# A change to a kernel

A Trainium2 kernel in raw Bass. Each change is traced through the code before it is run; then its result is given, and at the end why.

## The inputs

From the reference program:

~~~python
D_MODEL = 1024
BATCH = 1
SEQ = 256
DEPTH = 2
N_MIXERS = 2
D_PLE = 256
D_FF = 2816
RMS_EPS = 1e-6
SSD_EXPAND = 2
SSD_D_INNER = SSD_EXPAND * D_MODEL
SSD_HEAD_DIM = 64
SSD_HEADS = SSD_D_INNER // SSD_HEAD_DIM
SSD_GROUPS = 8
SSD_D_STATE = 128
SSD_CONV = 5
SSD_CHUNK = 128
SSD_BC = SSD_GROUPS * SSD_D_STATE
SSD_CONV_DIM = SSD_D_INNER + 4 * SSD_BC
SSD_IN_DIM = SSD_D_INNER + SSD_CONV_DIM + 2 * SSD_HEADS
GRID_W = 64
NA_HEAD_DIM = 64
NA_HEADS = D_MODEL // NA_HEAD_DIM
NA_WIN_ROWS = 8
NA_WIN_COLS = 16
NA_QBLOCK_COLS = 16
NA_KBLOCK_COLS = NA_QBLOCK_COLS + NA_WIN_COLS
NA_RPB_ROWS = 2 * NA_WIN_ROWS - 1
NA_RPB_COLS = 2 * NA_WIN_COLS - 1
N_SSD_LAYERS = (DEPTH + 1) // 2
N_NA_LAYERS = DEPTH // 2
DEPTH_2 = 1
HEAD_DIM = 64
N_HEADS_SB = 8
N_HEADS_FOX = 8
N_HEADS_MOBA = 8
BRANCH_WIDTH = 8 * HEAD_DIM
N_BRANCH = 3
D_FF_2 = 4 * D_MODEL
Q_BLOCK = 128
MOBA_BLOCK = 256
MOBA_TOPK = 3
MOBA_Q_CHUNK = 32
NEG_INF = -1e30
FORGET_BIAS_INIT = 2.0
def setup_inputs(seed=0):
    out = dict(first_inputs(seed))
    for name, value in second_inputs(seed + 1).items():
        if name != "x":
            out[name + "_2"] = value
    return out
def setup_inputs(seed=0):
    import zlib
    import numpy as np
    out = dict(_drawn_inputs(seed))
    spreads = {}
    factors = {'ffn1_norm': 4.668,
     'ffn2_norm': 7.13,
     'ple_norm': 27.648,
     'ple_post_norm': 21.557,
     'ssd_d': 7.285,
     'ssd_norm': 4.05,
     'na_q_norm': 24.889,
     'na_k_norm': 28.426,
     'na_rpb': 64.0,
     'norm_mix_2': 7.272,
     'norm_mlp_2': 17.704,
     'norm_final_2': 7.432,
     'b_forget_2': 2.8}
    for name, (base, spread) in spreads.items():
        noise = np.random.default_rng([zlib.crc32(name.encode()), seed]).standard_normal(out[name].shape)
        drawn = base * np.exp(spread * noise) if base else spread * noise
        out[name] = __import__('jax').numpy.asarray(drawn.astype(out[name].dtype))
    for name, factor in factors.items():
        out[name] = (out[name] * factor).astype(out[name].dtype)
    return out
~~~

## The kernel

This version passes the check below. Parts that the changes do not touch are left out, as marked.

~~~python
from contextlib import ExitStack
import numpy as np
import concourse.bass as bass
from concourse import mybir
F32 = mybir.dt.float32
F32R = mybir.dt.float32r
ALU = mybir.AluOpType
ACT = mybir.ActivationFunctionType
AX = mybir.AxisListType.X
P = 128
D = 1024
EPS = 1e-6
BIG = 1e30
NRAW, NSPL = 4, 3
TILE = 2048
C_ID, C_U, C_LO, C_SU, C_SL, C_NLO = (128 * i for i in range(6))
C_REL = 768
C_CM = C_REL + 384
C_NA = C_CM + 128
C_ONE = C_NA + 64
C_NEG = C_ONE + 1
C_HALF = C_NEG + 1
NCST = C_HALF + 2
NORMS = ["ffn1_norm", "mix_norm", "ffn2_norm", "ple_norm"]
PR_N = 0
PR_MIX2, PR_MLP2 = 64, 72
PR_SSD = 80
PR_CW = 96
PR_CB = PR_CW + 240
PR_QN = PR_CB + 48
PR_KN = PR_QN + 1
NPRM = PR_KN + 1
# ... lines 33 to 53 left out
class Queue:
    def __init__(self, name):
        self.name, self.items, self.count = name, [], 0
    def __call__(self, fn, *waits, inc=True):
        self.items.append((fn, [w for w in waits if w is not None], inc))
        if inc:
            self.count += 1
        return (self.name, self.count)
    def emit(self, eng, sems):
        met = {}
        for fn, waits, inc in self.items:
            for name, value in waits:
                if met.get(name, 0) < value:
                    eng.wait_ge(sems[name], value)
                    met[name] = value
            done = fn()
            if inc:
                done.then_inc(sems[self.name], 1)
def program(nc, dr, mem, banks, order):
    T, V, A, G = Queue("T"), Queue("V"), Queue("A"), Queue("G")
    S, AD = Queue("S"), A
    sems_used = {}
    found = []
    def mm(out, lhsT, rhs, *w, start, stop, inc=False, skip=False):
        return T(lambda: nc.tensor.matmul(out, lhsT, rhs, start=start, stop=stop, skip_group_check=skip), *w, inc=inc)
    def tr(out, in_, *w, inc=False):
        return T(lambda: nc.tensor.transpose(out, in_, ident), *w, inc=inc)
    def act(out, in_, func, *w, **kw):
        return A(lambda: nc.scalar.activation(out, in_, func, **kw), *w)
    def tt(q, out, a, b, op, *w):
        e = nc.vector if q is V else nc.gpsimd
        return q(lambda: e.tensor_tensor(out, a, b, op), *w)
    def ts(q, out, a, s1, s2, op0, op1, *w):
        e = nc.vector if q is V else nc.gpsimd
        if op1 is None:
            return q(lambda: e.tensor_scalar(out, a, s1, None, op0), *w)
        return q(lambda: e.tensor_scalar(out, a, s1, s2, op0, op1), *w)
    def stt(out, a, s, b, op0, op1, *w):
        return V(lambda: nc.vector.scalar_tensor_tensor(out, a, s, b, op0, op1), *w)
    def f(x):
        return x.bitcast(F32)
    def dma(q, name, out, in_, *w):
        e = nc.sync if q is S else nc.scalar if q is A else nc.gpsimd
        sems_used[name] = sems_used.get(name, 0) + 16
        q(lambda: e.dma_start(out, in_).then_inc(dr["sems"][name], 16), *w, inc=False)
        return (name, sems_used[name])
    cst, prm, hwb = mem["cst"], mem["prm"], mem["hwb"]
# ... lines 101 to 107 left out
    U, LO = cst[:, C_U:C_U + P], cst[:, C_LO:C_LO + P]
    SU, SL, NLO = cst[:, C_SU:C_SU + P], cst[:, C_SL:C_SL + P], cst[:, C_NLO:C_NLO + P]
    bf = [[] for _ in range(8)]
    class Rot:
        def __init__(self, *ids):
            self.ids, self.i, self.held = ids, 0, set()
        def get(self):
            b = self.ids[self.i % len(self.ids)]
            self.i += 1
            return b
        def take(self):
            b = self.get()
            while b in self.held:
                b = self.get()
            self.held.add(b)
            return b
        def give(self, b, *toks):
            bf[b] = list(toks)
            self.held.discard(b)
# ... lines 127 to 136 left out
    class Stream:
        def __init__(self):
            self.taken = self.split_n = self.dma_n = 0
            self.landed, self.hi_t, self.lo_t, self.rel = {}, {}, {}, {}
            self.pool_lo = False
        def load(self, n):
            if order is None or n >= len(order):
                return
            pieces, a, b = order[n]
            slot = mem["raw"][:, n % NRAW, 0:a * b].rearrange("p (a b) -> p a b", a=a)
            w = [self.hi_t[n - NRAW], self.lo_t[n - NRAW]] if n >= NRAW else []
            c = 0
            for src in pieces:
                wd = src.shape[2]
                tok = dma(S, f"d_w{n % NRAW}", slot[:, :, c:c + wd], src, *w)
                c += wd
            self.landed[n] = tok
        def split(self, n):
            pieces, a, b = order[n]
            raw = mem["raw"][:, n % NRAW, 0:a * b]
            hi, lo = mem["whi"][:, n % NSPL, 0:a * b], mem["wlo"][:, n % NSPL, 0:a * b]
            free = self.rel.get(n - NSPL)
            self.hi_t[n] = act(hi, raw, ACT.Identity, self.landed[n], free)
            self.lo_t[n] = tt(G if self.pool_lo else V, lo, raw, f(hi), ALU.subtract, self.hi_t[n], free)
            self.load(n + NRAW)
        def take(self, pieces, a, b, hold=False):
            n = self.taken
            self.taken += 1
            if order is None:
                found.append((pieces, a, b))
                n = 0
                v = lambda m: mem[m][:, 0, 0:a * b].rearrange("p (a b) -> p a b", a=a)
                return n, v("whi"), v("wlo"), []
            self.ahead(n + NSPL - hold)
            v = lambda m: mem[m][:, n % NSPL, 0:a * b].rearrange("p (a b) -> p a b", a=a)
            return n, v("whi"), v("wlo"), [self.hi_t[n], self.lo_t[n]]
        def ahead(self, n):
            while order is not None and self.split_n < min(n, len(order)):
                self.split(self.split_n)
                self.split_n += 1
        def done(self, n, tok):
            self.rel[n] = tok
    W = Stream()
    def wsrc(w, k0, nk, c0, nc_):
        return w[k0 * P:(k0 + nk) * P, c0:c0 + nc_].rearrange("(k p) c -> p k c", p=P)
    def featmajor(out, hi, lo, j, rhi, rlo, nk, *w):
        for k in range(nk):
            wk = list(w) if k == 0 else []
            mm(out, hi[:, k, j:j + P], rhi[:, k, :], *wk, start=k == 0, stop=False)
            mm(out, hi[:, k, j:j + P], rlo[:, k, :], start=False, stop=False)
            last = mm(out, lo[:, k, j:j + P], rhi[:, k, :], start=False, stop=k == nk - 1, inc=k == nk - 1)
        return last
    def featmajor_first(outs, hi, lo, rhi, rlo, nk, xw, *w):
        begun = set()
        for k in range(nk):
            for j, (b, out, bw) in enumerate(outs):
                wk = (list(w) if k + j == 0 else []) + (list(bw) if k == 0 else []) + ([xw[k][0]] if j == 0 else [])
                mm(out, hi[:, k, j * P:j * P + P], rhi[:, k, :], *wk, start=b not in begun, stop=False, skip=True)
                begun.add(b)
                mm(out, lo[:, k, j * P:j * P + P], rhi[:, k, :], start=False, stop=False, skip=True)
        toks = []
        for j, (b, out, bw) in enumerate(outs):
            for k in range(nk):
                t = mm(out, hi[:, k, j * P:j * P + P], rlo[:, k, :], xw[k][1], start=False, stop=k == nk - 1, inc=k == nk - 1, skip=True)
            toks.append(t)
        return toks
    def tokmajor(outs, hi, lo, xhi, xlo, k0, nk, first, final, *w, xw=None, ends=None):
        last = None
        if ends is not None:
            for t in range(2):
                a = 0
                for c, o in enumerate(outs[t]):
                    z = a + o.shape[1]
                    for k in range(nk):
# ... lines 211 to 215 left out
                        last = mm(o, xl, hi[:, k, a:z], xw[k][1] if xw else None, start=False, stop=final and e, inc=e)
                    ends[t].append(last)
                    a = z
            return last
        order_kt = [(k, t) for k in range(nk) for t in range(2)]
        for i, (k, t) in enumerate(order_kt):
# ... lines 222 to 227 left out
            if xw is not None:
                wk.append(xw[k][0])
                wl.append(xw[k][1])
            s0 = first and k == 0
            s1 = final and k == nk - 1
# ... lines 233 to 243 left out
    class Residual:
        def __init__(self):
            self.tok, self.sq = [[None] * 2 for _ in range(2)], [None] * 2
        def put(self, t, c, tok):
            self.tok[t][c] = tok
            k = slice(c * 512, (c + 1) * 512)
            self.sq[t] = act(xn[:, t, k], h[:, t, k], ACT.Square, tok, xnfree[0], scale=1.0 / 32, accum_out=ss[:, 2 * t + c:2 * t + c + 1])
            if t == 0 and c == 1:
                self.rstd(0)
        def rstd(self, t):
            if t == 0 and self.sq[0] is None:
                return self.r0
            b = ts(V, ms[:, t:t + 1], ss[:, 2 * t:2 * t + 1], ss[:, 2 * t + 1:2 * t + 2], EPS, ALU.add, ALU.add, self.sq[t])
            r = tt(G, rs[:, t:t + 1], ms[:, t:t + 1], half[:, t:t + 1], ALU.pow, b, cin)
            if t == 0:
                self.r0, self.sq[0] = r, None
            return r
    def parts(b, hi, lo, k0, gcol, *w):
        bank = banks[b]
        src = [bank[:, j * 256:j * 256 + 256] for j in range(2)]
        g, e1 = [prm[:, gcol + j:gcol + j + 1] for j in range(2)], []
        for j in range(2):
            e1.append(act(hi[:, k0 + j, :], src[j], ACT.Identity, *w, scale=g[j]))
        toks = []
        for j in range(2):
            e2 = stt(lo[:, k0 + j, :], src[j], g[j], f(hi[:, k0 + j, :]), ALU.mult, ALU.subtract, e1[1])
            toks.append([e1[j], e2])
        bf[b] = [e2]
        return toks
    def norm_T(h_tok, gcol, hT_free, bs=(4, 5, 6, 7), ahead=0):
# ... lines 274 to 285 left out
        for i, b in enumerate(bs):
            toks += parts(b, hThi, hTlo, 2 * i, gcol + 2 * i, last[b], pin, hT_free)
        xnfree[0] = last[bs[3]]
        return toks
# ... lines 290 to 296 left out
    def residual(ends, scalar, h_tok, base=4, *w):
        out = Residual()
        for t in range(2):
            for c in range(2):
                o, k = banks[base + 2 * t + c], slice(c * 512, (c + 1) * 512)
                e = stt(h[:, t, k], o, scalar[t] if isinstance(scalar, list) else scalar, h[:, t, k], ALU.mult, ALU.add,
                        ends[t][c], h_tok.tok[t][c], *w)
                bf[base + 2 * t + c] = [e]
                out.put(t, c, e)
        return out
    def ffn(h_tok, gcol, w_up, w_down, chunks, gated, after=None, ahead=0):
        xw = norm_T(h_tok, gcol, hT_free[0], (0, 1, 2, 3) if after else (4, 5, 6, 7), ahead)
        aft = after() if after else None
        rot = Rot(0, 1, 2, 3)
        act_tok = {}
        nf = w_down.shape[0]
        for c in range(chunks + 1):
            if c < chunks:
# ... lines 315 to 318 left out
                for half_ in range(2):
# ... lines 320 to 322 left out
                    for j in range(2):
                        b, q = (bs[j], half_) if gated else (bs[half_], j)
                        outs.append((b, banks[b][:, q * 256:q * 256 + 256], bf[b] if q == 0 else []))
                    if c + half_ == 0:
                        pe[0, 0], pe[0, 1] = featmajor_first(outs, hi, lo, hThi, hTlo, 8, xw, *w)
# ... lines 328 to 333 left out
                if gated:
                    for j in range(2):
# ... lines 336 to 342 left out
                        fa_free[i] = e3
                        act_tok[c].append([e2, e3])
                else:
                    for j in range(2):
# ... lines 347 to 356 left out
            if c >= 1:
                p = c - 1
                wid = 1 if gated else 2
                for q in range(wid):
                    fin_ = p == chunks - 1 and q == wid - 1
                    n, hi, lo, w = W.take([wsrc(w_down, (p * wid + q) * 2, 2, 0, D)], 2, D, fin_)
                    if gated:
                        sl = (nchunk[0] - (2 if c < chunks else 1)) % 3
                        xh, xl = aThi[:, sl, :, :], aTlo[:, sl, :, :]
                    else:
                        xh, xl = mem["a4hi"][:, p % 2, 2 * q:2 * q + 2, :], mem["a4lo"][:, p % 2, 2 * q:2 * q + 2, :]
# ... lines 368 to 370 left out
                    W.done(n, last)
                aT_free[sl if gated else ("m", p % 2)] = aT_free["last"] = last
        return residual(ends, 0.5 if gated else 1.0, h_tok), aft
    def ple_first(i, free, row_free, base):
        pT, pThi, pTlo, pp, row = (mem[x] for x in (f"pT{i}", f"pThi{i}", f"pTlo{i}", "pp", "row"))
# ... lines 376 to 384 left out
        def after():
            sp, mp, rp = st[:, 8:12], st[:, 12:14], st[:, 14:16]
            for t in range(2):
                for c in range(2):
                    o = pp[:, t, c * 512:(c + 1) * 512]
                    a = act(o, outs[t][c], ACT.Square, last, scale=1.0 / 32, accum_out=sp[:, 2 * t + c:2 * t + c + 1])
                    b = tt(V, o, outs[t][c], row[:, c * 512:(c + 1) * 512], ALU.mult, a, lr)
                    bf[base + 2 * t + c] = [b]
                m = ts(V, mp[:, t:t + 1], sp[:, 2 * t:2 * t + 1], sp[:, 2 * t + 1:2 * t + 2], EPS, ALU.add, ALU.add, a)
                r = tt(G, rp[:, t:t + 1], mp[:, t:t + 1], half[:, t:t + 1], ALU.pow, m)
            return b, r
        return after
    def ple_second(i, h_tok, first):
# ... lines 398 to 401 left out
        for c in range(2):
# ... lines 403 to 410 left out
            for t in range(2):
                o = sg[:, t, c * 512:(c + 1) * 512]
                e0 = act(o, outs[t][c], ACT.Sigmoid, ends[t][0])
                bf[4 + 2 * t + c] = [e0]
                e1 = stt(o, o, rp[:, t:t + 1], pp[:, t, c * 512:(c + 1) * 512], ALU.mult, ALU.mult, e0, *first)
                e2 = tt(V, h[:, t, c * 512:(c + 1) * 512], h[:, t, c * 512:(c + 1) * 512], o, ALU.add, e1)
                out.put(t, c, e2)
        return out
    def ssd(h_tok):
        m = mem
        xs, gate, yThi, yTlo = m["xs"], m["gate"], m["yThi"], m["yTlo"]
        w_in, w_out = dr["ssd_w_in"][0], dr["ssd_w_out"][0]
        dtb, alog, dsk = rows[:, 0:64], rows[:, 64:128], rows[:, 128:160]
# ... lines 424 to 428 left out
        for c in range(4):
# ... lines 430 to 436 left out
            for t in range(2):
                e = act(gate[:, 2 * c:2 * c + 2, t, :], banks[b2[t]][:, :].rearrange("p (g c) -> p g c", g=2), ACT.Silu, last)
                bf[b2[t]] = [e]
                gtok[2 * c] = gtok[2 * c + 1] = e
        A(lambda: nc.scalar.preload_act_table_set("natural_log_exp_and_others"), inc=False)
        n, hi, lo, w = W.take([wsrc(w_in, 0, 8, 8192, 64)], 8, 64)
        b2 = [rot.get(), rot.get()]
        last = tokmajor([[banks[b][:, 0:64]] for b in b2], hi, lo, hThi, hTlo, 0, 8, True, True, *w, *bf[b2[0]], *bf[b2[1]])
        W.done(n, last)
        for t in range(2):
            e = tt(V, dta[:, t, :], banks[b2[t]][:, 0:64], dtb, ALU.add, last, rin)
            bf[b2[t]] = [e]
        e = act(dtmp, dta, ACT.Abs, e)
        e = act(dtmp, dtmp, ACT.Exp, e, scale=-1.0)
        ea = act(aexp, alog, ACT.Exp, rin)
        e = act(dtmp, dtmp, ACT.Ln, e, cin, bias=one)
        edt = stt(dt, dta, 0.0, dtmp, ALU.max, ALU.add, e)
        e = edta = stt(dta, dt, -1.0, aexp.unsqueeze(1).to_broadcast([P, 2, 64]), ALU.mult, ALU.mult, edt, ea)
        b = rot.get()
        o = banks[b]
        mm(o[:, 0:32], U, dta[:, 0, 0:32], e, *bf[b], start=True, stop=True)
        mm(o[:, 32:64], LO, dta[:, 0, 32:64], start=True, stop=True)
        mm(o[:, 64:96], U, dta[:, 1, 0:32], start=True, stop=True)
        mm(o[:, 96:128], LO, dta[:, 1, 32:64], start=True, stop=True)
        mm(o[:, 128:160], SL, dta[:, 0, 0:32], start=True, stop=True)
        pe = mm(o[:, 160:192], SU, dta[:, 1, 32:64], start=True, stop=True, inc=True)
        ecum = V(lambda: nc.vector.tensor_copy(cumk, o[:, 0:128].rearrange("p (t c) -> p t c", t=2)), pe)
        e1 = act(dkd, o[:, 128:192], ACT.Exp, ecum)
        e2 = act(eoff[:, 0:32], o[:, 32:64], ACT.Exp, pe)
        eeo = act(eoff[:, 32:64], o[:, 64:96], ACT.Exp, pe)
        bf[b] = [eeo]
        e = tt(V, dtd[:, 0:32], dt[:, 0, 0:32], dkd[:, 0:32], ALU.mult, e1)
        edtd = tt(V, dtd[:, 32:64], dt[:, 1, 32:64], dkd[:, 32:64], ALU.mult, e1)
        b = rot.get()
        for u, (t, d) in enumerate((t, d) for t in range(2) for d in range(2)):
            pe = mm(banks[b][0:32, u * P:u * P + P], dta[:, t, 32 * d:32 * d + 32], (U, LO)[d], *(bf[b] if u == 0 else []),
                    start=True, stop=True, inc=u == 3)
        e = act(m["ct"][0:32, :], banks[b][0:32, :], ACT.Identity, pe)
        bf[b] = [e]
        ecs = dma(A, "d_cs", dr["cum"].rearrange("u h q -> h u q"), m["ct"][0:32, :].rearrange("h (u q) -> h u q", u=4), e)
        ehw = ts(V, hwb[:, :], prm[:, PR_CW:PR_CW + 288], 0.5, None, ALU.mult, None, pin)
        cv, th = m["cv"], m["th"]
        cv_free, th_free = {}, {}
        def conv(b, blks, slots, pe_tok, scaled):
            src = [banks[b][:, j * 256:j * 256 + 256] for j in range(2)]
            if scaled:
                wt = lambda blk, j: hwb[:, blk * 5 + j:blk * 5 + j + 1]
                bt = lambda blk: hwb[:, 240 + blk:241 + blk]
            else:
                wt = lambda blk, j: prm[:, PR_CW + blk * 5 + j:PR_CW + blk * 5 + j + 1]
                bt = lambda blk: prm[:, PR_CB + blk:PR_CB + blk + 1]
            for j in range(2):
                i = slots[j]
                e = act(cv[:, i, :], src[j], ACT.Identity, pe_tok, ehw, pin, cv_free.get(i), scale=wt(blks[j], 2), bias=bt(blks[j]))
            ev = [e, e]
            for k in (0, 1, 3, 4):
                for j in range(2):
                    o, d = cv[:, slots[j], :], k - 2
                    lo_, hi_ = max(0, -d), 256 - max(0, d)
                    ev[j] = stt(o[:, lo_:hi_], src[j][:, lo_ + d:hi_ + d], wt(blks[j], k), o[:, lo_:hi_], ALU.mult, ALU.add, ev[j])
            bf[b] = [ev[1]]
            return ev
        prot, trot = Rot(0, 1), Rot(2, 3)
        xtok = {}
        def x_rows(g, es):
            b, sl = trot.get(), [(2 * g) % 4, (2 * g + 1) % 4]
            for j in range(2):
                for t in range(2):
                    pe = tr(banks[b][:, t * 256 + j * P:t * 256 + j * P + P], cv[:, sl[j], t * P:(t + 1) * P],
                            es[j], *(bf[b] if j + t == 0 else []), inc=j + t == 2)
            cv_free[sl[0]] = cv_free[sl[1]] = pe
            e = act(xs[:, g, :, :].rearrange("p t c -> p (t c)"), banks[b][:, :], ACT.Identity, pe)
            bf[b] = [e]
            xtok[g] = e
        late, convd = [], []
        def x_silu():
            if convd:
                g, sl, ev = convd.pop()
                late.append((g, [act(cv[:, sl[j], :], cv[:, sl[j], :], ACT.Silu, ev[j]) for j in range(2)]))
        for g in range(8):
            n, hi, lo, w = W.take([wsrc(w_in, 0, 8, 2048 + g * 256, 256)], 8, 256)
            b = prot.get()
            for j in range(2):
                pe = featmajor(banks[b][:, j * 256:j * 256 + 256], hi, lo, j * P, hThi, hTlo, 8, *w, *(bf[b] if j == 0 else []))
            W.done(n, pe)
            x_silu()
            if len(late) == 2:
                x_rows(*late.pop(0))
            sl = [(2 * g) % 4, (2 * g + 1) % 4]
            convd.append((g, sl, conv(b, [2 * g, 2 * g + 1], sl, pe, False)))
        bc, xd, xdd, E, Wt, cbm, cbo = m["bc"], m["xd"], m["xdd"], m["E"], m["Wt"], m["cbm"], m["cbo"]
        yt, yt2, sqj = m["yt"], m["yt2"], m["row"][:, :].rearrange("p (g t c) -> p g t c", g=2, t=2)
        ssy = st[:, 16:32]
        rot3 = Rot(2, 3, 5)
        free, ytok, bctok, xdtok, sktok = {}, {}, {}, {}, {}
        etok, cbtok, wtok, ygtok, cumtok = {}, {}, {}, {}, {}
        units = [(t, d) for t in range(2) for d in range(2)]
        def project(g, d):
            base = 4096 + 2048 * d
            n, hi, lo, w = W.take([wsrc(w_in, 0, 8, base + g * P, P), wsrc(w_in, 0, 8, base + 1024 + g * P, P)], 8, 256)
            b = prot.get()
            for j in range(2):
                pe = featmajor(banks[b][:, j * 256:j * 256 + 256], hi, lo, j * P, hThi, hTlo, 8, *w, *(bf[b] if j == 0 else []))
            W.done(n, pe)
            hT_free[0] = pe
            def after():
                ev = conv(b, [16 + 16 * d + g, 24 + 16 * d + g], [2 * d, 2 * d + 1], pe, True)
                for j in range(2):
                    i = 2 * d + j
                    e1 = act(th[:, i, :], cv[:, i, :], ACT.Tanh, ev[j], th_free.get(i))
                    e2 = stt(bc[:, g % 2, i, :], th[:, i, :], 1.0, cv[:, i, :], ALU.add, ALU.mult, e1, free.get(("bc", g % 2)))
                    cv_free[i] = th_free[i] = e2
                    bctok[g, d] = e2
            return after
        def scaled_x(g):
            hs = lambda x: x.rearrange("p t (h c) -> p t h c", h=4)
            for d in range(2):
                dv = dt[:, :, 32 * d + 4 * g:32 * d + 4 * g + 4].unsqueeze(3).to_broadcast([P, 2, 4, 64])
                tt(G, hs(xd[:, g % 2, d, :, :]), hs(xs[:, g, :, :]), dv, ALU.mult, xtok[g], edt, free.get(("xd", g % 2)))
                dv2 = dtd[:, 32 * d + 4 * g:32 * d + 4 * g + 4].unsqueeze(2).to_broadcast([P, 4, 64])
                e = tt(G, xdd[:, g % 2, d, :].rearrange("p (h c) -> p h c", h=4),
                       xs[:, g, d, :].rearrange("p (h c) -> p h c", h=4), dv2, ALU.mult, edtd, free.get(("xd", g % 2)))
                xdtok[g] = e
            dv = dsk[:, 4 * g:4 * g + 4].unsqueeze(1).unsqueeze(3).to_broadcast([P, 2, 4, 64])
            sktok[g] = tt(G, hs(yt[:, g % 2, :, :]), hs(xs[:, g, :, :]), dv, ALU.mult, rin, free.get(("yt", g % 2)), ygtok[g - 2][1] if g >= 2 else None)
        def fetch(g):
            cum = dr["cum"]
            src = bass.AP(cum.tensor, cum.offset + 4 * g * P, [[0, P], [32 * P, 4], [1, 4 * P]])
            cumtok[g] = dma(A, "d_cf", E[:, :, :], src, ecs, free.get("E"))
        def decays(g):
            for u, (t, d) in enumerate(units):
                for j in range(4):
                    hh = 32 * d + 4 * g + j
                    e = ts(V, E[:, u, j * P:(j + 1) * P], E[:, u, j * P:(j + 1) * P], cumk[:, t, hh:hh + 1], 0.0, ALU.subtract, ALU.min,
                           cumtok[g], ecum)
                etok[t, d] = act(E[:, u, :], E[:, u, :], ACT.Exp, e)
        def products(g):
            B = [bc[:, g % 2, 0, :], bc[:, g % 2, 2, :]]
            C = [bc[:, g % 2, 1, :], bc[:, g % 2, 3, :]]
            w0 = bf[4] + [bctok[g, 0], bctok[g, 1]]
            for d in range(2):
                for t in range(2):
                    c0 = (2 * d + t) * P
                    pe4 = mm(banks[4][:, c0:c0 + P], B[d][:, t * P:(t + 1) * P], C[d][:, t * P:(t + 1) * P],
                             *(w0 if d + t == 0 else []), start=True, stop=True, inc=d + t == 2)
            bo = rot3.get()
            mm(banks[bo][:, 0:P], B[0][:, 0:P], C[0][:, P:2 * P], *bf[bo], start=True, stop=True)
            peo = mm(banks[bo][:, P:2 * P], B[1][:, P:2 * P], C[1][:, 0:P], start=True, stop=True, inc=True)
            free["bc", g % 2] = peo
            cbtok[g] = act(cbo[:, :], banks[bo][:, 0:256], ACT.Identity, peo, free.get("cbo"))
            bf[bo] = [cbtok[g]]
            for d in range(2):
                mk = (U, LO)[d].unsqueeze(1).to_broadcast([P, 2, P])
                ecb = tt(V, cbm[:, 2 * d:2 * d + 2, :], banks[4][:, d * 256:d * 256 + 256].rearrange("p (t c) -> p t c", t=2),
                         mk, ALU.mult, pe4, free.get("cbm"))
            bf[4] = [ecb]
            for u, (t, d) in enumerate(units):
                e = tt(V, Wt[:, t, d, :].rearrange("p (h c) -> p h c", h=4), E[:, u, :].rearrange("p (h c) -> p h c", h=4),
                       cbm[:, 2 * d + t, :].unsqueeze(1).to_broadcast([P, 4, P]), ALU.mult, etok[t, d], ecb, free.get("W"))
                wtok[t, d] = free["E"] = free["cbm"] = e
        def outputs(g):
            mm(banks[7][:, 256:512], cbo[:, 0:P], xdd[:, g % 2, 0, :], cbtok[g], xdtok[g], *bf[7], start=True, stop=True)
            pe7 = mm(banks[7][:, 0:256], cbo[:, P:2 * P], xdd[:, g % 2, 1, :], start=True, stop=True, inc=True)
            free["cbo"] = pe7
            first = True
            for t, d in units:
                for j in range(4):
                    w = (bf[6] if first else []) + ([wtok[t, d]] if j == 0 else [])
                    pey = mm(banks[6][:, t * 256 + j * 64:t * 256 + j * 64 + 64], Wt[:, t, d, j * P:(j + 1) * P],
                             xd[:, g % 2, d, t, j * 64:(j + 1) * 64], *w, start=first, stop=t == 1 and d == 1 and j == 3,
                             inc=j == 3 and t + d == 2, skip=True)
                    first = False
            free["W"] = free["xd", g % 2] = pey
            y2 = yt[:, g % 2, :, :].rearrange("p t c -> p (t c)")
            z2 = yt2[:, :, :].rearrange("p t c -> p (t c)")
            ev = eoff.rearrange("p (t h) -> p t h", t=2)[:, :, 4 * g:4 * g + 4].unsqueeze(3).to_broadcast([P, 2, 4, 64])
            e2 = tt(V, yt2[:, :, :].rearrange("p t (h c) -> p t h c", h=4), banks[7][:, :].rearrange("p (t h c) -> p t h c", t=2, h=4), ev,
                    ALU.mult, pe7, eeo, ygtok[g - 1][0] if g else None)
            bf[7] = [e2]
            e1 = tt(V, y2, banks[6][:, :], y2, ALU.add, pey, sktok[g])
            bf[6] = [e1]
            e1 = tt(G, y2, y2, z2, ALU.add, e1, e2)
            e1 = tt(G, y2, y2, gate[:, g, :, :].rearrange("p t c -> p (t c)"), ALU.mult, e1, gtok[g])
            ygtok[g] = [e1]
        def columns_of(g):
            b = rot3.get() if g < 7 else 5
            for j in range(2):
                for t in range(2):
                    pe = tr(banks[b][:, j * 256 + t * P:j * 256 + t * P + P], yt[:, g % 2, t, j * P:(j + 1) * P],
                            ygtok[g][0], *(bf[b] if j + t == 0 else []), inc=j + t == 2)
            free["yt", g % 2] = pe
            for t in range(2):
                e2 = act(sqj[:, g % 2, t, :], yt[:, g % 2, t, :], ACT.Square, ygtok[g][0], ygtok[g - 2][1] if g > 1 else None, accum_out=ssy[:, 2 * g + t:2 * g + t + 1])
            ygtok[g].append(e2)
            ytok[g] = parts(b, yThi, yTlo, 2 * g, PR_SSD + 2 * g, pe, xdtok[g], sktok[g])
        fetch(0)
        W.pool_lo = True
        aft = project(0, 0)
        x_silu()
        x_rows(*late.pop(0))
        x_rows(*late.pop(0))
        aft()
        scaled_x(0)
        project(0, 1)()
        decays(0)
        for g in range(8):
            if g < 7:
                project(g + 1, 0)()
            products(g)
            if g < 7:
                aft = project(g + 1, 1)
            if g:
                columns_of(g - 1)
            if g < 7:
                fetch(g + 1)
                scaled_x(g + 1)
                aft()
            outputs(g)
            if g < 7:
                decays(g + 1)
        W.pool_lo = False
        acc0 = [[banks[2 * t + c] for c in range(2)] for t in range(2)]
        free_at = free["W"]
        for g in range(8):
            if g == 7:
                columns_of(7)
            n, hi, lo, w = W.take([wsrc(w_out, 2 * g, 2, 0, D)], 2, D, g == 7)
            fw = bf[0] + bf[1] + bf[2] + bf[3] if g == 0 else []
            ends = [[], []] if g == 7 else None
            last = tokmajor(acc0, hi, lo, yThi, yTlo, 2 * g, 2, g == 0, g == 7, *w, *fw, xw=ytok[g], ends=ends)
            W.done(n, last)
        e2 = ygtok[7][1]
        e = V(lambda: nc.vector.tensor_reduce(ss[:, 0:2], ssy.rearrange("p (g t) -> p t g", t=2), AX, ALU.add), e2)
        e = ts(V, ms, ss[:, 0:2], 1.0 / 2048, EPS, ALU.mult, ALU.add, e)
        r = tt(G, rs, ms, half, ALU.pow, e)
        first = ple_first(0, [free_at], e2, 4)
        return residual(ends, [rs[:, 0:1], rs[:, 1:2]], h_tok, 0, r), first
    def natt(h_tok, tb_tok):
        m = mem
        qn, v, qT, kT, tb, bm, sr, pt, sq = m["qn"], m["nv"], m["qT"], m["kT"], m["tb"], m["bm"], m["sr"], m["pt"], m["sq"]
        w_qkv, w_out = dr["na_w_qkv"][0], dr["na_w_out"][0]
        xw = norm_T(h_tok, PR_N + 8 * 5, hT_free[0])
        eq = ts(V, st[:, 32:33], prm[:, PR_QN:PR_QN + 1], 0.125, None, ALU.mult, None, pin)
        gains = [st[:, 32:33], prm[:, PR_KN:PR_KN + 1]]
        rot, trot = Rot(0, 1, 2, 3), Rot(4, 5, 6, 7)
        qfree, sqfree = {}, {}
        ttok = {}
        cnt = 0
        late = []
        def transposes(item):
            which, c, toks = item
            dst = (qT, kT)[which]
            for pb in range(2):
                b = trot.get()
                for j in range(2):
# ... lines 692 to 704 left out
        for c6 in range(6):
# ... lines 706 to 722 left out
            for t in range(2):
# ... lines 724 to 726 left out
                sv, mv, rv = (st[:, 40 + 32 * x + 8 * slot:48 + 32 * x + 8 * slot] for x in range(3))
                e1 = V(lambda a=sv, b=sq[:, i, :].rearrange("p (h c) -> p h c", h=8): nc.vector.tensor_reduce(a, b, AX, ALU.add), e0,
                       qfree.get(slot))
                sqfree[i] = e1
                e1 = ts(V, mv, sv, 1.0 / 64, EPS, ALU.mult, ALU.add, e1)
                e1 = tt(G, rv, mv, half[:, 0:1].to_broadcast([P, 8]), ALU.pow, e1)
                e1 = tt(V, qn[:, slot, :].rearrange("p (h c) -> p h c", h=8), banks[b2[t]][:, :].rearrange("p (h c) -> p h c", h=8),
                        rv.unsqueeze(2).to_broadcast([P, 8, 64]), ALU.mult, e1, qfree.get(slot))
                bf[b2[t]] = [e1]
                toks.append((slot, e1))
            late.append((which, c, toks))
        rot = Rot(0, 1, 2, 3, 4, 5, 6, 7)
        oThi, oTlo = hThi, hTlo
# ... lines 740 to 742 left out
        def bias(hd):
            for t in range(2):
                base = tb[:, hd, :]
                ap = list(base.ap)
                win = bass.AP(base.tensor, base.offset + 249 - (3 - 2 * t) * 31, [list(ap[0]), [-31, 4], [-1, 64]])
                bmt[hd] = tt(G, bm[:, hd % 3, t, :].rearrange("p (r c) -> p r c", r=4), win, nam, ALU.add, *tb_tok, cin,
                             free.get(("bm", hd % 3)))
        free["q"] = qfree[0]
        state = {}
        mx, nm, rsum, rinv = st[:, 136:142], st[:, 142:148], st[:, 148:154], st[:, 154:160]
        def scores(hd):
            blk, p0 = hd // 2, 64 * (hd % 2)
            b = rot.take()
            for t in range(2):
                pe = mm(banks[b][:, t * 256:t * 256 + 256], qT[p0:p0 + 64, blk, t * P:(t + 1) * P], kT[p0:p0 + 64, blk, :],
                        ttok[0, blk], ttok[1, blk], *(bf[b] if t == 0 else []), start=True, stop=True, inc=t == 1)
            state[hd] = b, pe
        def exps(hd):
            i, (b, pe) = hd % 3, state[hd]
            s = sr[:, hd % 4, :]
            e = tt(V, s, banks[b][:, :], bm[:, i, :, :].rearrange("p t c -> p (t c)"), ALU.add, pe, bmt[hd], free.get(("sr", hd % 4)))
            rot.give(b, e)
            free["bm", i] = e
            x = nm[:, 2 * i:2 * i + 2]
            e = V(lambda: nc.vector.tensor_reduce(x, s.rearrange("p (t c) -> p t c", t=2), AX, ALU.max, negate=True), e)
            for t in range(2):
                y = s[:, t * 256:t * 256 + 256]
                e1 = act(y, y, ACT.Exp, e, bias=nm[:, 2 * i + t:2 * i + t + 1], accum_out=rsum[:, 2 * i + t:2 * i + t + 1])
            state[hd] = e1
        def normalise(hd):
            i = hd % 3
            e = V(lambda: nc.vector.reciprocal(rinv[:, 2 * i:2 * i + 2], rsum[:, 2 * i:2 * i + 2]), state[hd])
            for t in range(2):
                y = sr[:, hd % 4, t * 256:t * 256 + 256]
                e2 = ts(V, y, y, rinv[:, 2 * i + t:2 * i + t + 1], None, ALU.mult, None, e)
            state[hd] = e2
        def stage2(hd):
            i, b = hd % 4, rot.take()
            for kt in range(2):
                for t in range(2):
                    pe = tr(banks[b][:, kt * 256 + t * P:kt * 256 + t * P + P], sr[:, i, t * 256 + kt * P:t * 256 + kt * P + P],
                            state[hd], *(bf[b] if kt + t == 0 else []), inc=kt + t == 2)
            free["sr", i] = pe
            e = act(pt[:, hd % 2, :], banks[b][:, :], ACT.Identity, pe, free.get(("pt", hd % 2)))
            rot.give(b, e)
            state[hd] = e
        def stage3(hd):
            p0 = 64 * (hd % 2)
            if hd % 2 == 0:
                state["o"] = rot.take()
            b = state["o"]
            for kt in range(2):
                pe = mm(banks[b][p0:p0 + 64, 0:256], v[:, kt, hd * 64:hd * 64 + 64], pt[:, hd % 2, kt * 256:kt * 256 + 256],
                        state[hd], vt, *(bf[b] if kt == 0 and hd % 2 == 0 else []), start=kt == 0, stop=kt == 1, inc=kt == 1)
            free["pt", hd % 2] = state[hd] = pe
            obank[hd] = b
        def split_o(hd):
            if hd % 2:
                k, b = hd // 2, obank[hd]
                e1 = act(oThi[:, k, :], banks[b][:, 0:256], ACT.Identity, state[hd], hT_free[0])
                e2 = tt(V, oTlo[:, k, :], banks[b][:, 0:256], f(oThi[:, k, :]), ALU.subtract, e1)
                rot.give(b, e1, e2)
                otok[k] = [e1, e2]
# ... lines 806 to 814 left out
        for k, c in ((0, 0), (0, 1), (1, 0), (1, 1)):
# ... lines 816 to 827 left out
            for t in range(2):
                e = tt(V, h[:, t, c * 512:(c + 1) * 512], banks[bs[t]], h[:, t, c * 512:(c + 1) * 512], ALU.add, ends[t][0], h_tok.tok[t][c])
                bf[bs[t]] = [e]
                out.put(t, c, e)
        return out, first
    def three(h_tok):
# ... lines 834 to 855 left out
        def v_tiles(col, br):
            b2 = [rot.get(), rot.get()]
            for k in range(2):
                n, hi, lo, w = W.take([wsrc(w_in, 4 * k, 4, col, 512)], 4, 512)
                fw = bf[b2[0]] + bf[b2[1]] if k == 0 else []
                last = tokmajor([[banks[b][:, :]] for b in b2], hi, lo, hThi, hTlo, 4 * k, 4, k == 0, k == 1, *w, *fw)
                W.done(n, last)
            for t in range(2):
                e = act(v3[:, br, t, :], banks[b2[t]][:, :], ACT.Identity, last)
                bf[b2[t]] = [e]
            vtok[br] = e
# ... lines 867 to 876 left out
        for t in range(2):
            e = tt(V, lsg[:, t, :], banks[b2[t]][:, 0:8], rows[:, 160:168], ALU.add, last, rin)
            bf[b2[t]] = [e]
        A(lambda: nc.scalar.preload_act_table_set("natural_log_exp_and_others"), inc=False)
        e = act(lt[:, :, :], lsg[:, :, :], ACT.Abs, e)
        e = act(lt[:, :, :], lt[:, :, :], ACT.Exp, e, scale=-1.0)
        e = act(lt[:, :, :], lt[:, :, :], ACT.Ln, e, bias=one)
        elsg = stt(lsg[:, :, :], lsg[:, :, :], 0.0, lt[:, :, :], ALU.min, ALU.subtract, e)
        b = rot.get()
        mm(banks[b][:, 0:8], U, lsg[:, 0, :], elsg, *bf[b], start=True, stop=True)
        mm(banks[b][:, 8:16], U, lsg[:, 1, :], start=True, stop=False)
        pe = mm(banks[b][:, 8:16], one.to_broadcast([P, P]), lsg[:, 0, :], start=False, stop=True, inc=True)
        ecq = V(lambda: nc.vector.tensor_copy(cq[:, :, :], banks[b][:, 0:16].rearrange("p (t c) -> p t c", t=2)), pe)
        bf[b] = [ecq]
        grot = Rot(0, 1)
        gtok, gstate = {}, {}
        def gate_half(i, j):
            if j == 0:
                gstate["t"] = W.take([wsrc(w_in, 0, 8, 4616 + i * 256, 256)], 8, 256)
                gstate["b"] = grot.get()
            (n, hi, lo, w), b = gstate["t"], gstate["b"]
            pe = featmajor(banks[b][:, j * 256:j * 256 + 256], hi, lo, j * P, hThi, hTlo, 8, *w, *(bf[b] if j == 0 else []))
            if j:
                W.done(n, pe)
                hT_free[0] = pe
                e = act(gts[:, 2 * i:2 * i + 2, :].rearrange("p a b -> p (a b)"), banks[b][:, :], ACT.Identity, pe)
                bf[b] = [e]
                gtok[i] = e
# ... lines 905 to 909 left out
        def two(x):
            ap = list(x.ap)
            return bass.AP(x.tensor, x.offset, [list(ap[0]), [256, 2], [1, P]])
        def qkap(which, hd, lo_, hi_):
            p0 = 64 * (hd % 2)
            return qk[p0:p0 + 64, which, hd // 2, lo_:hi_]
        def scores(br, hd, b):
            w = bf[b] + [qktok[2 * br, hd // 2], qktok[2 * br + 1, hd // 2]]
            q, k = 2 * br, 2 * br + 1
            if br == 0:
                mm(banks[b][:, 0:256], qkap(k, hd, 0, P), qkap(q, hd, 0, 256), *w, start=True, stop=True)
                return mm(banks[b][:, 256:384], qkap(k, hd, P, 256), qkap(q, hd, P, 256), start=False, stop=True, inc=True, skip=True)
            mm(banks[b][:, 0:P], qkap(q, hd, 0, P), qkap(k, hd, 0, P), *w, start=True, stop=True)
            return mm(banks[b][:, P:384], qkap(q, hd, P, 256), qkap(k, hd, 0, 256), start=True, stop=True, inc=True)
        def stage0(n):
            br, hd = n // 8, n % 8
            if br == 1:
# ... lines 927 to 930 left out
                c = ck[:, n % 2, :]
                e1 = tt(V, two(c), banks[b][:, 0:256].rearrange("p (a b) -> p a b", a=2), cm.unsqueeze(1).to_broadcast([P, 2, P]), ALU.add, pe,
                        free.get(("ck", n % 2)))
                e2 = act(c[:, P:256], banks[b][:, 0:P], ACT.Identity, e1)
# ... lines 935 to 962 left out
        def stage1b(n):
            br, i, (b, e) = n // 8, n % 3, state[n]
            s = s1[:, n % 4, :]
            if br == 0:
                e = stt(s, banks[b][:, 0:384], 0.0, s, ALU.max, ALU.add, e)
                e = tt(V, two(s), two(s), SU.unsqueeze(1).to_broadcast([P, 2, P]), ALU.mult, e)
            else:
                e = r = V(lambda: nc.vector.reciprocal(rinv[:, 2 * i:2 * i + 2], rsum[:, 2 * i:2 * i + 2]), e)
                for t, (a, z) in enumerate(segs):
                    e = ts(V, s[:, a:z], s[:, a:z], rinv[:, 2 * i + t:2 * i + t + 1], None, ALU.mult, None, r)
            state[n] = b, e
# ... lines 974 to 994 left out
        def stage2b(n):
            if n < 8:
                o = s2[:, n % 4, :]
                state[n] = tt(V, two(o), two(o), SU.unsqueeze(1).to_broadcast([P, 2, P]), ALU.mult, state[n])
        otok = {}
        def stage3(n):
            br, hd, j = n // 8, n % 8, n % 4
            p0 = 64 * (hd % 2)
            if hd % 2 == 0:
                state["o"] = arot.take()
            b = state["o"]
            mm(banks[b][p0:p0 + 64, 0:256], v3[:, br, 0, hd * 64:hd * 64 + 64], s2[:, j, 0:256], state[n], vtok[br],
               *(bf[b] if hd % 2 == 0 else []), start=True, stop=False, skip=True)
            pe = mm(banks[b][p0:p0 + 64, P:256], v3[:, br, 1, hd * 64:hd * 64 + 64], s2[:, j, 256:384], start=False, stop=True, inc=True, skip=True)
            free["s2", j] = pe
            state[n] = b, pe
        def stage4(n):
            br, hd = n // 8, n % 8
            if hd % 2:
                b, pe = state[n]
                otok[br] = act(oT[:, br * 4 + hd // 2, :], banks[b][:, 0:256], ACT.Identity, pe)
                arot.give(b, otok[br])
            if hd == 7:
                o4 = oT[:, br * 4:br * 4 + 4, :].rearrange("p a b -> p (a b)")
                hi4, lo4 = (oS[:, 2 * br + x, :, :].rearrange("p a b -> p (a b)") for x in range(2))
                e1 = act(hi4, o4, ACT.Identity, otok[br])
                ostok[br] = [e1, tt(V if br == 2 else G, lo4, o4, f(hi4), ALU.subtract, e1)]
# ... lines 1022 to 1033 left out
        def sigmoid(br):
            x = gts[:, 8 * br:8 * br + 8, :].rearrange("p a b -> p (a b)")
            sig[br] = act(x, x, ACT.Sigmoid, *[gtok[4 * br + i] for i in range(4)])
# ... lines 1037 to 1117 left out
    def put(name, shape, dt=F32, offset=None):
        size = int(np.prod(shape[1:])) * 4
        o = at[0] if offset is None else offset
        mem[name] = nc.alloc_sbuf_tensor_at(name, list(shape), dt, offset=o)
        if offset is None:
            at[0] += (size + 63) // 64 * 64
        return o + (size + 63) // 64 * 64
# ... lines 1125 to 1141 left out
    def phase(*items):
        o = z
        for name, shape, *dt in items:
            o = put(name, shape, dt[0] if dt else F32, o)
        if o > 229368:
            raise ValueError(f"{items[-1][0]} ends at {o}")
        return o
# ... lines 1149 to 1173 left out
def build(nc, dr):
    mem = layout(nc)
    with ExitStack() as ctx:
        banks = [ctx.enter_context(nc.psum_tensor(f"bank{i}", [P, 512], F32))[:, :] for i in range(8)]
        names = ["T", "V", "A", "G", "S", "d_x", "d_x1", "d_c", "d_p", "d_r", "d_pt", "d_row", "d_tb", "d_out", "d_cs", "d_cf"] + [f"d_w{i}" for i in range(NRAW)]
        sems = {n: ctx.enter_context(nc.semaphore("s_" + n)) for n in names}
# ... lines 1180 to 1184 left out
        def _(e):
            q["S"].emit(e, sems)
        @block.scalar
        def _(e):
            q["A"].emit(e, sems)
        @block.vector
        def _(e):
            q["V"].emit(e, sems)
        @block.gpsimd
        def _(e):
            q["G"].emit(e, sems)
        @block.tensor
        def _(e):
            q["T"].emit(e, sems)
WHOLE = ["x", "ffn1_w_gu", "ffn1_w_down", "ffn2_w_gu", "ffn2_w_down", "ple_w_gate", "ple_w_proj", "ple_post_norm", "ssd_w_in",
         "ssd_dt_bias", "ssd_a_log", "ssd_d", "ssd_w_out", "na_w_qkv", "na_w_out", "w_in_2", "b_forget_2", "w_branch_2",
         "w_out_2", "w_up_2", "w_down_2", "norm_final_2"]
def columns(a):
    return np.asarray(a).reshape(-1, P).T
def kernel(**inputs):
# ... lines 1205 to 1219 left out
    for name, v in arrays.items():
        ins["in_" + name] = v
        dr[name] = nc.dram_tensor("in_" + name, v.shape, F32, kind="ExternalInput").ap()
    dr["cum"] = nc.dram_tensor("cum", (4, 32, P), F32, kind="Internal").ap()
    dr["out"] = nc.dram_tensor("out_0", (1, 256, D), F32, kind="ExternalOutput").ap()
# ... lines 1225 to 1228 left out
~~~

## The check

Each version is built for the chip and then run in the instruction-level simulator with its race detector on. The run must end, and the outputs must be finite and agree with the reference within bounds. A version can fail by a data race, a semaphore race, a deadlock, NaN or inf, wrong values, a read of memory that it has not written, or a refusal by the build. The simulator fills memory that was never written with NaN and refuses most reads of bytes that still belong to an earlier tile. The race detector takes semaphore waits and drains, with what follows from them, as order. Queue order serves between TensorE's matmuls and transposes, except in the row-tile case below; on another engine it does not order a compute instruction's write after an earlier compute instruction's read, whatever the distance. It also counts as data races, when nothing orders them, two engines on one PSUM bank and 32-partition quadrant, reads included; two matmuls from different row tiles of one tiling mode into one bank and quadrant; and two Pool instructions in which different Q7 cores both read or both write the same 16 partitions, the cores being counted from each operand's start partition. A wait on an engine's compute instruction covers its earlier compute instructions. Most reads of SBUF or PSUM bytes last written under another tensor's name are refused, padding included.

## Change 1, to the kernel above

~~~diff
--- before.py
+++ after.py
@@ -488,14 +488,16 @@
             for j in range(2):
                 i = slots[j]
                 e = act(cv[:, i, :], src[j], ACT.Identity, pe_tok, ehw, pin, cv_free.get(i), scale=wt(blks[j], 2), bias=bt(blks[j]))
-            ev = [e, e]
-            for k in (0, 1, 3, 4):
-                for j in range(2):
-                    o, d = cv[:, slots[j], :], k - 2
-                    lo_, hi_ = max(0, -d), 256 - max(0, d)
-                    ev[j] = stt(o[:, lo_:hi_], src[j][:, lo_ + d:hi_ + d], wt(blks[j], k), o[:, lo_:hi_], ALU.mult, ALU.add, ev[j])
-            bf[b] = [ev[1]]
-            return ev
+            def others():
+                ev = [e, e]
+                for k in (0, 1, 3, 4):
+                    for j in range(2):
+                        o, d = cv[:, slots[j], :], k - 2
+                        lo_, hi_ = max(0, -d), 256 - max(0, d)
+                        ev[j] = stt(o[:, lo_:hi_], src[j][:, lo_ + d:hi_ + d], wt(blks[j], k), o[:, lo_:hi_], ALU.mult, ALU.add, ev[j])
+                bf[b] = [ev[1]]
+                return ev
+            return others
         prot, trot = Rot(0, 1), Rot(2, 3)
         xtok = {}
         def x_rows(g, es):
@@ -523,7 +525,7 @@
             if len(late) == 2:
                 x_rows(*late.pop(0))
             sl = [(2 * g) % 4, (2 * g + 1) % 4]
-            convd.append((g, sl, conv(b, [2 * g, 2 * g + 1], sl, pe, False)))
+            convd.append((g, sl, conv(b, [2 * g, 2 * g + 1], sl, pe, False)()))
         bc, xd, xdd, E, Wt, cbm, cbo = m["bc"], m["xd"], m["xdd"], m["E"], m["Wt"], m["cbm"], m["cbo"]
         yt, yt2, sqj = m["yt"], m["yt2"], m["row"][:, :].rearrange("p (g t c) -> p g t c", g=2, t=2)
         ssy = st[:, 16:32]
@@ -531,7 +533,7 @@
         free, ytok, bctok, xdtok, sktok = {}, {}, {}, {}, {}
         etok, cbtok, wtok, ygtok, cumtok = {}, {}, {}, {}, {}
         units = [(t, d) for t in range(2) for d in range(2)]
-        def project(g, d):
+        def project(g, d, hold=False):
             base = 4096 + 2048 * d
             n, hi, lo, w = W.take([wsrc(w_in, 0, 8, base + g * P, P), wsrc(w_in, 0, 8, base + 1024 + g * P, P)], 8, 256)
             b = prot.get()
@@ -539,8 +541,10 @@
                 pe = featmajor(banks[b][:, j * 256:j * 256 + 256], hi, lo, j * P, hThi, hTlo, 8, *w, *(bf[b] if j == 0 else []))
             W.done(n, pe)
             hT_free[0] = pe
+            taps = lambda: conv(b, [16 + 16 * d + g, 24 + 16 * d + g], [2 * d, 2 * d + 1], pe, True)
+            others = None if hold else taps()
             def after():
-                ev = conv(b, [16 + 16 * d + g, 24 + 16 * d + g], [2 * d, 2 * d + 1], pe, True)
+                ev = (others or taps())()
                 for j in range(2):
                     i = 2 * d + j
                     e1 = act(th[:, i, :], cv[:, i, :], ACT.Tanh, ev[j], th_free.get(i))
@@ -625,23 +629,25 @@
                     pe = tr(banks[b][:, j * 256 + t * P:j * 256 + t * P + P], yt[:, g % 2, t, j * P:(j + 1) * P],
                             ygtok[g][0], *(bf[b] if j + t == 0 else []), inc=j + t == 2)
             free["yt", g % 2] = pe
+            ytok[g] = parts(b, yThi, yTlo, 2 * g, PR_SSD + 2 * g, pe, xdtok[g], sktok[g])
             for t in range(2):
                 e2 = act(sqj[:, g % 2, t, :], yt[:, g % 2, t, :], ACT.Square, ygtok[g][0], ygtok[g - 2][1] if g > 1 else None, accum_out=ssy[:, 2 * g + t:2 * g + t + 1])
             ygtok[g].append(e2)
-            ytok[g] = parts(b, yThi, yTlo, 2 * g, PR_SSD + 2 * g, pe, xdtok[g], sktok[g])
         fetch(0)
         W.pool_lo = True
-        aft = project(0, 0)
+        aft = project(0, 0, True)
         x_silu()
         x_rows(*late.pop(0))
         x_rows(*late.pop(0))
         aft()
         scaled_x(0)
-        project(0, 1)()
+        aft = project(0, 1)
+        aft()
+        aft = project(1, 0)
         decays(0)
         for g in range(8):
             if g < 7:
-                project(g + 1, 0)()
+                aft()
             products(g)
             if g < 7:
                 aft = project(g + 1, 1)
@@ -652,6 +658,8 @@
                 scaled_x(g + 1)
                 aft()
             outputs(g)
+            if g < 6:
+                aft = project(g + 2, 0)
             if g < 7:
                 decays(g + 1)
         W.pool_lo = False
~~~

### Trace

1. Hunks in order.
   - `conv`: the centre tap (A queue, `cv` slots, reads bank `b`) still issues on the call. The four V taps and `bf[b] = [ev[1]]` move into a returned `others()`.
   - x loop: `conv(...)()` calls both halves at once (slots 0..3, banks 0/1).
   - `project(g, d, hold=False)`: without hold, the centre tap issues at projection time. `after()` runs the V taps, Tanh and the `bc` write.
   - `columns_of`: `parts` (A reads bank `b` and writes `yThi`, V writes `yTlo`) moves ahead of the two Squares (`yt` to `sqj`, `ssy`).
   - Prologue: `project(0, 0, True)`; `project(0, 1)` then `aft()`; `project(1, 0)` before `decays(0)`.
   - Loop: the head calls `aft()`; `project(g + 2, 0)` follows `outputs(g)` for g < 6.

2. Python closures. `others()` reads `e`, `src`, `slots`, `blks`, `wt` from its own `conv` call, and each call makes a new frame. `taps` reads `b` and `pe` of its own `project` frame, where `pe` is final after the j loop. `(others or taps())()` runs exactly one centre tap: a function is truthy, and None falls to `taps()`. Nothing is issued twice.

3. Loop pairing.
   - Before the loop, (0,0) and (0,1) are finished and (1,0) is open.
   - g=0: head `aft()` closes (1,0); `project(1,1)` opens and closes before `outputs(0)`; (2,0) opens.
   - g=3: head closes (4,0); (4,1) opens and closes; (5,0) opens.
   - g=5: closes (6,0), (6,1) opens and closes, opens (7,0).
   - g=6: closes (7,0), (7,1) opens and closes, and no new one opens because `g < 6` fails.
   - g=7: no call.
   Each pair is projected once. `W.take` keeps the order (0,0),(0,1),(1,0),(1,1),(2,0)..., so the stream's sources match their consumers whichever way `order` is obtained.

4. Can an early centre tap overwrite a `cv` slot still in use? It waits `cv_free.get(i)` as that stands at issue.
   - (0,0) is held. Its tap issues in `aft()`, after both `x_rows`, which set `cv_free` of slots 0,1 (g=6) and 2,3 (g=7). Without hold the tap would have read an old token; the flag avoids that.
   - (0,1): slots 2,3 carry the g=7 transposes' T token.
   - (1,0): slots 0,1 carry e2 of (0,0), since `aft()` has run.
   - (2,0), opened after `outputs(0)`: e2 of (1,0), recorded at the head of g=0. (5,0) at g=3 gets e2 of (4,0), and (7,0) at g=5 gets e2 of (6,0).
   - (g+1,1): e2 of (g,1), recorded in the previous trip (for g=0, by the `aft()` before the loop).
   That e2 is the V op that reads `cv` and waits on Tanh, the A reader. So the A write waits for both readers and does not lean on A queue order.

5. Do the later V taps see the centre tap? `ev = [e, e]` holds the second act's A token, and a wait on it covers the first. Both slots are therefore written before the V read-modify-write, and each later tap waits its slot's `ev[j]`. Tanh waits `ev[j]` too. Between projection and `others()` nothing else touches those slots: (g+2,0) holds slots 0,1 across only `decays(g+1)`, and (g+1,1) holds slots 2,3 across `columns_of`, `fetch` and `scaled_x`. None of these names `cv`.

6. Since `bf[b]` is now set late, could a projection take a bank with stale tokens? `prot` is at index 8 after the x loop, so (0,0) takes bank 0, (0,1) bank 1, (1,0) bank 0, (1,1) bank 1, (2,0) bank 0. `project(1,0)` needs `bf[0]` from (0,0), whose `aft()` has run. `project(1,1)` needs `bf[1]` from (0,1), also done. `project(2,0)` needs `bf[0]` from (1,0), set at the head of g=0. The same spacing holds to (7,1). The token is the last V tap, which follows the A centre read, so T never writes bank 0 or 1 while A or V reads it. The Trainium skill's PSUM page makes any two engines on one bank and quadrant an error, even read with read: here V waits on `e` and T's `pe` precedes A. The output projection's `fw` takes `bf[0]` and `bf[1]` after both (7,d) closed.

7. Buffers read in `after()`. `free.get(("bc", g % 2))` is still looked up late. For (g+1,0) at the head of trip g it finds `peo` of `products(g-1)`, the last reader of that parity. (2,0) opens in trip 0 but writes `bc[:, 0]` only at the head of trip 1, after `products(0)`. `th_free` is likewise read late and holds the previous e2.

8. Weight splits. `take(n)` brings splits up to n+2, whose free token is `rel[n-1]`. `W.done(n-1)` comes right after each T group, before the next `take`, so the token exists. (1,0) and (7,0) both run with `pool_lo` True as before. The raw slot reload waits `hi_t` and `lo_t` of its old owner, so the `d_w` increments remain one generation at a time.

9. Deadlock? A now waits for the (g+1,1) projection before `columns_of(g-1)`, and for (g+2,0) before `decays(g+1)`. T's (g+2,0) group sits behind `outputs(g)`, which waits `wtok`, `xdtok`, `cbtok`, `bf[6]` and `bf[7]`, all issued earlier. Its weights were split at earlier takes. Every wait passed anywhere names a token returned by an earlier call, and each queue emits in call order, so the wait graph follows one global order. No cycle can form.

10. `columns_of` reorder. `parts` waits `pe`, `xdtok[g]`, `sktok[g]`, none dependent on the Squares of the same `columns_of` call. `pe` itself waits `ygtok[g][0]`, so the gate multiply is complete before `yThi` and `yTlo` are written. What relied on a Square being ahead of `parts`? Anyone holding `ytok` or `bf[b]` formerly covered the Squares; now not.
   - `yt` reuse: `sktok[g+2]` waits `ygtok[g][1]`, the Square token, explicitly, and the V and G updates chain from it. It is appended in `columns_of(g)`, run in trip g+1 before `scaled_x(g+2)`.
   - `sqj` reuse: the Square waits `ygtok[g - 2][1]`.
   - `ssy`: the reduce waits `ygtok[7][1]`, a later A token covering all sixteen accumulations.
   - `row`: `ple_first` receives that token as `row_free`.
   - Later phases: `residual` waits `r`, which descends from that reduce.
   `ple_first` and `layout` are partly left out. `ple_first` still gets `free_at`, issued before the g=7 Squares in either form, so its other buffers get the same guard.

11. Last bank of this path: `columns_of(7)` uses bank 5, and `bf[5]` is the V token of `parts`, which waits on the A reads of that bank. The Squares touch no PSUM. `E`, `fetch` and `d_cf` keep their order: `fetch(g+1)` waits `free["E"]`, a V token after the previous `cumtok` wait.

12. Operands and values. No new instruction or buffer appears, and the arithmetic per slot keeps its tap order k = 2, 0, 1, 3, 4. Identity only moves in the A queue. `hT_free[0]` still ends as the T token of (7,1).

13. Weighing. No fault was met. The riskiest new access is the early centre-tap write of (g+2,0) into `cv` slots 0,1 while bank 0 is refilled. It is closed by `cv_free[i] = th_free[i] = e2` and `bf[b] = [ev[1]]`, both recorded by `aft()` at the head of the trip before that projection is issued. The first hand-over from the x phase is closed by `project(0, 0, True)`. The forecast is a pass.

Verdict before the run: it passes the check (chance of passing: 95 in 100).

### Result

The version passed the check.

## Why change 1 passed

A near version failed with a data race:

~~~text
RaceCondition: Single-core race (core 0)
WRITE(cv_84) without proper synchronization with prior op READ(cv_84) which is PE instruction #2059, but this WRITE is only synchronized with PE instructions through #2058.
Prior Instruction I-8400 :  PE Matmult wait:S[s_A]>=168 out=[dt.float32@bank2_set:[[512, 128], [1, 128]]] in=[dt.float32@cst_49_set:[[1348, 128], [1, 128]], dt.float32@cv_84_set:[[1024, 128], [1, 128]]] start_tensor_calc=True stop_tensor_calc=True is_transpose=True tile_size=(128, 128) tile_position=(0, 0) 
[cut]
~~~

From that version to this one:

~~~diff
--- before.py
+++ after.py
@@ -534,5 +534,5 @@
         etok, cbtok, wtok, ygtok, cumtok = {}, {}, {}, {}, {}
         units = [(t, d) for t in range(2) for d in range(2)]
-        def project(g, d):
+        def project(g, d, hold=False):
             base = 4096 + 2048 * d
             n, hi, lo, w = W.take([wsrc(w_in, 0, 8, base + g * P, P), wsrc(w_in, 0, 8, base + 1024 + g * P, P)], 8, 256)
@@ -542,7 +542,8 @@
             W.done(n, pe)
             hT_free[0] = pe
-            others = conv(b, [16 + 16 * d + g, 24 + 16 * d + g], [2 * d, 2 * d + 1], pe, True)
+            taps = lambda: conv(b, [16 + 16 * d + g, 24 + 16 * d + g], [2 * d, 2 * d + 1], pe, True)
+            others = None if hold else taps()
             def after():
-                ev = others()
+                ev = (others or taps())()
                 for j in range(2):
                     i = 2 * d + j
@@ -629,11 +630,11 @@
                             ygtok[g][0], *(bf[b] if j + t == 0 else []), inc=j + t == 2)
             free["yt", g % 2] = pe
+            ytok[g] = parts(b, yThi, yTlo, 2 * g, PR_SSD + 2 * g, pe, xdtok[g], sktok[g])
             for t in range(2):
                 e2 = act(sqj[:, g % 2, t, :], yt[:, g % 2, t, :], ACT.Square, ygtok[g][0], ygtok[g - 2][1] if g > 1 else None, accum_out=ssy[:, 2 * g + t:2 * g + t + 1])
             ygtok[g].append(e2)
-            ytok[g] = parts(b, yThi, yTlo, 2 * g, PR_SSD + 2 * g, pe, xdtok[g], sktok[g])
         fetch(0)
         W.pool_lo = True
-        aft = project(0, 0)
+        aft = project(0, 0, True)
         x_silu()
         x_rows(*late.pop(0))
~~~

The place most likely to break is the hand-over of `cv` slots 0 and 1 from the x phase to `project(0, 0, ...)`. When that call is made, `x_rows` has not yet run for x groups 6 and 7. Group 6 uses `sl` = 0, 1, the slots that (0,0) will write. `conv` looks up `cv_free.get(i)` when its centre tap is issued, so an early tap would get the token left by group 4 and would not wait for group 6's transposes.

The passing version writes `aft = project(0, 0, True)`. With `hold`, `others` is None, and `(others or taps())()` issues the tap inside `aft()`, after both `x_rows` calls have set `cv_free`.

The near version had `others = conv(...)` in `project` with no `hold`. Its message reports a `cv_84` write ordered with PE only through #2058, against PE #2059, a transpose reading `cv_84` into `bank2_set`. Group 6's transposes go to bank 2. Likely #2058 is the last matmul of the (0,0) projection, which the tap waits for as `pe_tok`, and #2059 is group 6's first transpose. The rule is the check's: only waits and drains, with what follows from them, order two engines.

The early tap of (0,1) finds in `cv_free` of slots 2 and 3 the token of group 7's transposes, since both `x_rows` calls have run. For the early taps after it, `cv_free[i] = th_free[i] = e2` and `bf[b] = [ev[1]]` are already recorded when the next projection on the same slots and bank is issued.

Moving `parts` ahead of the Squares is safe because reuse of `yt` and `sqj` in the loop waits on `ygtok[g - 2][1]`, and after it the `ssy` reduce, from which `residual`'s `r` descends, and `ple_first`'s load of `row` wait on `ygtok[7][1]`.

On a chip. No chip run of this version is shown, and a pass in the simulator leaves that open.

The trace in hindsight. The forecast was right. Step 4 decided it: it named group 6's slots 0 and 1 and said that "Without hold the tap would have read an old token", which the near version's race bears out. Recounted against the code: `prot` stands at 8 gets after the x loop, `take(n)` splits up to n+2 with `rel[n-1]`, and the Squares make sixteen accumulations. Step 10's remark on the other buffers of `ple_first` rests on left-out lines. The pass settles for the simulator the doubts on deadlock (step 9), the early refill of bank 0 (step 6) and the moved `parts` (step 10). The near version still had the old `parts` order, so its run says nothing about that move.

To carry over. When a write is issued earlier and its wait is looked up in a table at issue time, as with `cv_free.get(i)`, check for each first call after a phase change that the last readers have already recorded their token.
